# A change to a kernel

A Trainium2 kernel in Tile. Each change is traced through the code before it is run; then its result is given, and at the end why.

## The inputs

From the reference program:

~~~python
D_MODEL = 1024
BATCH = 1
SEQ = 1024
DEPTH = 1
CTX_LEN = 256
GRID_W = 64
D_CONV = 1024
CONV_W = 3
N_Q_HEADS = 8
N_KV_HEADS = 2
HEAD_DIM = 128
GROUP = N_Q_HEADS // N_KV_HEADS
ROPE_THETA = 10000.0
D_FF = 2816
Q_BLOCK = 128
EPS = 1e-6
N_MOD = 9
Q_W = N_Q_HEADS * HEAD_DIM
KV_W = N_KV_HEADS * HEAD_DIM
PIECE_WIDTHS = (D_CONV, D_CONV, D_CONV, Q_W, KV_W, KV_W, 2 * D_MODEL)
D_IN = int(sum(PIECE_WIDTHS))
SPLITS = tuple(int(s) for s in np.cumsum(PIECE_WIDTHS)[:-1])
kernel_name = "hybrid_shortconv_gqa_macaron_dit_layer"
_drawn_inputs = setup_inputs
def setup_inputs(seed: int = 0) -> dict:
    key = jax.random.key(seed)
    ks = jax.random.split(key, 24)
    def nrm(k, shape, scale):
        return jax.random.normal(k, shape, jnp.float32) * scale
    def gain(k, shape):
        return 1.0 + 0.1 * jax.random.normal(k, shape, jnp.float32)
    L = DEPTH
    return {
        "x": nrm(ks[0], (BATCH, SEQ, D_MODEL), 1.0),
        "c": nrm(ks[1], (BATCH, D_MODEL), 1.0),
        "ctx": nrm(ks[2], (BATCH, CTX_LEN, D_MODEL), 1.0),
        "c_ctx": nrm(ks[3], (D_MODEL,), 1.0),
        "w_mod": nrm(ks[4], (L, D_MODEL, N_MOD * D_MODEL), 0.5 * D_MODEL ** -0.5),
        "b_mod": nrm(ks[5], (L, N_MOD * D_MODEL), 0.02),
        "norm1_g": gain(ks[6], (L, D_MODEL)),
        "norm2_g": gain(ks[7], (L, D_MODEL)),
        "norm3_g": gain(ks[8], (L, D_MODEL)),
        "ffn1_w_in": nrm(ks[9], (L, D_MODEL, 2 * D_FF), D_MODEL ** -0.5),
        "ffn1_w_out": nrm(ks[10], (L, D_FF, D_MODEL), D_FF ** -0.5),
        "w_in": nrm(ks[11], (L, D_MODEL, D_IN), D_MODEL ** -0.5),
        "conv_w": nrm(ks[12], (L, CONV_W, D_CONV), CONV_W ** -0.5),
        "q_norm_g": gain(ks[13], (L, HEAD_DIM)),
        "k_norm_g": gain(ks[14], (L, HEAD_DIM)),
        "w_branch_conv": nrm(ks[15], (L, D_CONV, D_MODEL), D_CONV ** -0.5),
        "w_branch_attn": nrm(ks[16], (L, Q_W, D_MODEL), Q_W ** -0.5),
        "w_out": nrm(ks[17], (L, D_MODEL, D_MODEL), D_MODEL ** -0.5),
        "ffn2_w_in": nrm(ks[18], (L, D_MODEL, 2 * D_FF), D_MODEL ** -0.5),
        "ffn2_w_out": nrm(ks[19], (L, D_FF, D_MODEL), D_FF ** -0.5),
        "final_g": gain(ks[20], (D_MODEL,)),
    }
def setup_inputs(seed=0):
    import zlib
    import numpy as np
    out = dict(_drawn_inputs(seed))
    spreads = {}
    factors = {'ctx': 8.0,
     'c_ctx': 5.192,
     'b_mod': 2.722,
     'norm1_g': 3.453,
     'norm3_g': 4.015,
     'q_norm_g': 8.0,
     'k_norm_g': 8.0}
    for name, (base, spread) in spreads.items():
        noise = np.random.default_rng([zlib.crc32(name.encode()), seed]).standard_normal(out[name].shape)
        drawn = base * np.exp(spread * noise) if base else spread * noise
        out[name] = __import__('jax').numpy.asarray(drawn.astype(out[name].dtype))
    for name, factor in factors.items():
        out[name] = (out[name] * factor).astype(out[name].dtype)
    return out
~~~

## The kernel

This version passes the check below. Parts that the changes do not touch are left out, as marked.

~~~python
import math
from contextlib import ExitStack
import concourse.bass as bass
import concourse.tile as tile
from concourse import mybir
from concourse._compat import with_exitstack
from concourse.masks import make_identity
F32 = mybir.dt.float32
F32R = mybir.dt.float32r
I32 = mybir.dt.int32
AF = mybir.ActivationFunctionType
ALU = mybir.AluOpType
AX = mybir.AxisListType
PSUM = bass.MemoryType.PSUM
DRAM = bass.MemoryType.DRAM
P = 128
D = 1024
KD = D // P
L = 1024
CT = 256
FF = 2816
NH = FF // P
HD = 128
NQ = 8
NKV = 2
EPS = 1e-6
SCALE = HD ** -0.5
D_IN = 6656
O_BG, O_CG, O_VC, O_Q, O_K, O_V, O_GC, O_GA = 0, 1024, 2048, 3072, 4096, 4352, 4608, 5632
C0, C1, CC = ("l", 0, 512), ("l", 512, 512), ("c", 0, CT)
A_BUFS = 38
W_BUFS = 4
AHEAD = 2
SIDE_FROM = 6
STEPS = (0, 12, 12, 12, 10, 8, 14)
WAIT = 4
RESIDENT, AH2, AH3 = 2, 5, 6
SLOT = 1024
@with_exitstack
def tile_dit_layer(
    ctx: ExitStack,
    tc: tile.TileContext,
    x: bass.AP,
    c: bass.AP,
    ctxt: bass.AP,
    c_ctx: bass.AP,
    w_mod: bass.AP,
    b_mod: bass.AP,
    norm1_g: bass.AP,
    norm2_g: bass.AP,
    norm3_g: bass.AP,
    ffn1_w_in: bass.AP,
    ffn1_w_out: bass.AP,
    w_in: bass.AP,
    conv_w: bass.AP,
    q_norm_g: bass.AP,
    k_norm_g: bass.AP,
    w_bc: bass.AP,
    w_ba: bass.AP,
    w_out: bass.AP,
    ffn2_w_in: bass.AP,
    ffn2_w_out: bass.AP,
    final_g: bass.AP,
    rope: bass.AP,
    out: bass.AP,
):
    nc = tc.nc
    strict = [False]
    class Engine:
        def __init__(self, engine):
            self.engine = engine
        def __getattr__(self, name):
            def issue(*args, **kw):
                inst = getattr(self.engine, name)(*args, **kw)
                if strict[0]:
                    tc.keep_in_program_order(inst)
                return inst
            return issue
    act, dve, pool, pe, sp = (Engine(e) for e in (nc.scalar, nc.vector, nc.gpsimd, nc.tensor, nc.sync))
    const = ctx.enter_context(tc.tile_pool(name="const", bufs=1))
    apool = ctx.enter_context(tc.tile_pool(name="apool", bufs=A_BUFS))
    wpool = ctx.enter_context(tc.tile_pool(name="wpool", bufs=5))
    tpool = ctx.enter_context(tc.tile_pool(name="tpool", bufs=11))
    spool = ctx.enter_context(tc.tile_pool(name="spool", bufs=4))
    psum = ctx.enter_context(tc.tile_pool(name="psum", bufs=4, space=PSUM))
    dram = ctx.enter_context(tc.tile_pool(name="dram", bufs=1, space=DRAM))
    n_tiles = [0]
    def uniq(s):
        n_tiles[0] += 1
        return f"{s}_{n_tiles[0]}"
    def atile(name, shape=(P, SLOT), dt=F32):
        return apool.tile(list(shape), dt, tag="A", name=uniq(name))
    def ttile(name, n=512, dt=F32):
        t = tpool.tile([P, 512], dt, tag="t", name=uniq(name))
        return t[:, :n]
    def small(name, n, dt=F32):
        return spool.tile([P, n], dt, tag=f"s{n}_{name}", name=uniq(name))
    def ps_s(n=512):
        return psum.tile([P, 512], F32, tag="s", name=uniq("ps"), bufs=5)[:, :n]
    def ps_t(n=512):
        return psum.tile([P, 512], F32, tag="t", name=uniq("pt"), bufs=2)[:, :n]
    def ps_o(n=512):
        return psum.tile([P, 512], F32, tag="o", name=uniq("po"), bufs=1)[:, :n]
    def matmul(out, w, x, start, stop, pinned=False):
        inst = pe.matmul(out, w, x, start=start, stop=stop)
        if pinned:
            tc.keep_in_program_order(inst)
    def transpose(out, in_, pinned=False):
        n = in_.shape[0]
        inst = pe.transpose(out, in_, ident[:n, :n])
        if pinned:
            tc.keep_in_program_order(inst)
    def load(out, in_, pinned=False):
        inst = sp.dma_start(out=out, in_=in_)
        if pinned:
            tc.keep_in_program_order(inst)
    ident = const.tile([P, P], F32, name="ident")
    make_identity(nc, ident[:])
    ones = const.tile([P, 1], F32, name="ones")
    dve.memset(ones[:], 1.0)
    ones_r = const.tile([P, 1], F32R, name="ones_r")
    act.copy(out=ones_r[:], in_=ones[:])
    cols = const.tile([P, P], F32, name="cols")
    bcol = const.tile([P, 72], F32, name="bcol")
    voff, n_vec = {}, [0]
    def load_vectors(group, rows):
        raw = ttile("vraw", P)
        r0 = 0
        for name, v in rows:
            n = v.shape[0] // P
            load(out=raw[r0 : r0 + n, :], in_=v.rearrange("(a b) -> a b", b=P))
            voff[name] = n_vec[0] + r0
            r0 += n
        pv = ps_t(r0)
        transpose(pv, raw[:r0, :])
        dst = bcol[:] if group == "b" else cols[:, n_vec[0] : n_vec[0] + r0]
        dve.tensor_copy(out=dst, in_=pv)
        n_vec[0] += r0 if group != "b" else 0
    load_vectors(0, [("c", c[0]), ("cc", c_ctx), ("g1", norm1_g[0])])
    def col(name, k=0):
        o = voff[name] + k
        return cols[:, o : o + 1]
    silu_c = const.tile([P, 16], F32, name="silu_c")
    act.activation(out=silu_c[:], in_=cols[:, :16], func=AF.Silu)
    modl = const.tile([P, 72], F32, name="modl")
    modc = const.tile([P, 40], F32, name="modc")
    def split(src, hi, lo, lo_eng=None, hi_eng=None):
        if hi_eng is dve:
            dve.tensor_copy(out=hi, in_=src)
        else:
            act.copy(out=hi, in_=src)
        (lo_eng or dve).tensor_sub(out=lo, in0=src, in1=hi.bitcast(F32))
    def load_parts(name, src, pinned=False):
        t = atile(name, (P, 2, 512), F32R)
        raw = t[:, 1].bitcast(F32)
        load(raw, src, pinned)
        split(raw, t[:, 0], t[:, 1])
        return t
    def load_w(src, shape, lo_eng=None, pinned=False):
        raw = wpool.tile([P, SLOT], F32, tag="raw", name=uniq("raw"), bufs=3)
        hi = wpool.tile([P, SLOT], F32R, tag="wh", name=uniq("wh"), bufs=W_BUFS)
        lo = wpool.tile([P, SLOT], F32R, tag="wl", name=uniq("wl"), bufs=W_BUFS)
        a, b = shape
        n = a * b
        v = lambda t: t[:, :n].rearrange("p (a b) -> p a b", a=a)
        load(v(raw), src, pinned)
        split(raw[:, :n], hi[:, :n], lo[:, :n], lo_eng)
        return v(hi), v(lo)
    def load_cols(w, o, lo_eng=None, pinned=False):
        return load_w(w[:, o : o + P].rearrange("(k p) n -> p k n", p=P), (KD, P), lo_eng, pinned)
    def mm3(ps, terms, k0=0, k1=None):
        last = len(terms) - 1
        for i, (wh, wl, xh, xl) in list(enumerate(terms))[k0:k1]:
            matmul(ps, wh, xh, start=(i == 0), stop=False)
            matmul(ps, wh, xl, start=False, stop=False)
            matmul(ps, wl, xh, start=False, stop=(i == last))
    def rsqrt_cols(a, n):
        y = small("rs_y", n)
        t = small("rs_t", n)
        dve.tensor_scalar(
            out=y[:].bitcast(I32), in0=a.bitcast(I32), scalar1=-0.5, scalar2=1597463007.0,
            op0=ALU.mult, op1=ALU.add,
        )
        for _ in range(3):
            dve.scalar_tensor_tensor(out=t[:], in0=y[:], scalar=-0.5, in1=y[:], op0=ALU.mult, op1=ALU.mult)
            dve.tensor_mul(out=t[:], in0=t[:], in1=a)
            dve.scalar_tensor_tensor(out=y[:], in0=t[:], scalar=1.5, in1=y[:], op0=ALU.add, op1=ALU.mult)
        return y
    def rstd_cols(accs, n, dim):
        nt = n // P
        pss = ps_t(nt)
        for j in range(nt):
            for i, acc in enumerate(accs):
                matmul(
                    pss[:, j : j + 1], acc[:, j * P : (j + 1) * P], ones[:], start=(i == 0),
                    stop=(i == len(accs) - 1), pinned=True,
                )
        a = small("rs_a", nt)
        dve.tensor_scalar(out=a[:], in0=pss, scalar1=dim * EPS, scalar2=None, op0=ALU.add)
        return rsqrt_cols(a[:], nt)
    def bcast(y, n):
        pr = ps_t(n)
        for j in range(n // P):
            transpose(pr[:, j * P : (j + 1) * P], y[:, j : j + 1].to_broadcast([P, P]), pinned=True)
        return pr
    def later_mod(m, halves=(0, 1), streams=None):
        if streams is None:
            streams = (0, 1) if m < 5 else (0,)
        for half in halves:
            accs = [ttile(f"macc{v}") for v in streams]
            o = m * D + half * 512
            for k in range(KD):
                raw = ttile("rawm")
                load(out=raw, in_=w_mod[0, k * P : (k + 1) * P, o : o + 512])
                for acc, v in zip(accs, streams):
                    s = silu_c[:, v * 8 + k : v * 8 + k + 1]
                    if v:
                        t = ttile("mprod") if k else acc
                        act.activation(out=t, in_=raw, func=AF.Copy, scale=s)
                        if k:
                            pool.tensor_add(out=acc, in0=acc, in1=t)
                    elif k == 0:
                        dve.tensor_scalar(out=acc, in0=raw, scalar1=s, scalar2=None, op0=ALU.mult)
                    else:
                        dve.scalar_tensor_tensor(out=acc, in0=raw, scalar=s, in1=acc, op0=ALU.mult, op1=ALU.add)
# ... lines 226 to 246 left out
            yield
    def fetch_mod(m, half):
        raws = []
        for kk in range(KD // 2):
            raw = atile("rawm", (P, 2, 512))
            o = m * D + half * 512
            load(out=raw[:], in_=w_mod[0, kk * 256 : (kk + 1) * 256, o : o + 512].rearrange("(a p) n -> p a n", p=P))
            raws.append(raw)
        return raws
    def column_adds(m, half, pm, streams):
        c0 = m * 8 + half * 4
        for i, v in enumerate(streams):
            dve.tensor_add(
                out=(modl, modc)[v][:, c0 : c0 + 4], in0=pm.rearrange("p (k v) -> p v k", v=len(streams))[:, i],
                in1=bcol[:, c0 : c0 + 4],
            )
    def first_mod(m, half, raws):
        sc = silu_c[:].rearrange("p (v k) -> p k v", k=KD)
        pr = ps_s()
# ... lines 266 to 270 left out
        act.copy(out=row[:2], in_=pr[:2])
# ... lines 272 to 276 left out
        yield
    def second_mod(m, half, raws):
        acc = ttile("macc")
        for k in range(KD):
            raw, s = raws[k // 2][:, k % 2], silu_c[:, k : k + 1]
            if k:
                dve.scalar_tensor_tensor(out=acc, in0=raw, scalar=s, in1=acc, op0=ALU.mult, op1=ALU.add)
            else:
                dve.tensor_scalar(out=acc, in0=raw, scalar1=s, scalar2=None, op0=ALU.mult)
            yield
        ah, al = ttile("acch", dt=F32R), ttile("accl", dt=F32R)
        split(acc, ah, al)
        yield
        pr = ps_s()
        matmul(pr[:1], ones_r[:], ah, start=True, stop=False)
        matmul(pr[:1], ones_r[:], al, start=False, stop=True)
        row = ttile("mrow")
        act.copy(out=row[:1], in_=pr[:1])
        yield
        pm = ps_t(4)
        for j in range(4):
            transpose(pm[:, j : j + 1], row[:1, j * P : (j + 1) * P])
        column_adds(m, half, pm, (0,))
        yield
    def norm_gain(name, m, gname):
        g = {}
        for s in "l" if m >= 5 else "lc":
            g[s] = const.tile([P, 8], F32, name=f"{name}_{s}")
            part_gain(g[s], m, gname, s, 0, 8)
        return g
    def part_gain(t, m, gname, s, a, b):
        mod, c0, o = (modl if s == "l" else modc), (m + 1) * 8, voff[gname]
        dve.tensor_scalar(
            out=t[:, a:b], in0=mod[:, c0 + a : c0 + b], scalar1=1.0, scalar2=math.sqrt(D), op0=ALU.add, op1=ALU.mult
        )
        dve.tensor_mul(out=t[:, a:b], in0=t[:, a:b], in1=cols[:, o + a : o + b])
    def half_gate(name, m):
        g = {}
        for s, mod in (("l", modl), ("c", modc)):
            if s == "c" and m >= 5:
                continue
            t = const.tile([P, 8], F32, name=f"{name}_{s}")
            dve.tensor_scalar(out=t[:], in0=mod[:, m * 8 : (m + 1) * 8], scalar1=0.5, scalar2=None, op0=ALU.mult)
            g[s] = t
        return g
    class Latents:
        def __init__(self, name):
            self.name, self.t = name, {}
        def pair(self, k, i):
            if (k, i) not in self.t:
                self.t[k, i] = atile(self.name, (P, 2, 512))
            return self.t[k, i]
        def __call__(self, k, ch):
            s, o, n = ch
            a = o % 512
            return self.pair(k % 4, o // 512)[:, k // 4, a : a + n]
    class Context:
        def __init__(self, name, dt=F32):
            self.t = [atile(name, (P, 4, CT), dt) for _ in range(2)]
        def __call__(self, k, ch=CC):
            return self.t[k // 4][:, k % 4]
    def sum_squares(xs, ch):
        n = ch[2]
        acc, acc2 = ttile("sq_acc", n), ttile("sq_acc2", n)
        for k in range(KD):
            sq = (acc, acc2)[k] if k < 2 else ttile("sq", n)
            act.activation(out=sq, in_=xs(k, ch), func=AF.Square)
            if k >= 2:
                a, eng = ((acc, dve), (acc2, pool))[k % 2]
                eng.tensor_add(out=a, in0=a, in1=sq)
        dve.tensor_add(out=acc, in0=acc, in1=acc2)
        return acc
    def modulated_norm(xs, hh, hl, ch, gain, mod, m):
        s, o, n = ch
        acc = sum_squares(xs, ch)
        yield
        y = rstd_cols([acc], n, D)
        yield
        pr = bcast(y, n)
        for k in range(KD):
            if k:
                yield
            t = ttile("nt", n)
            dve.tensor_mul(out=t, in0=xs(k, ch), in1=pr)
            dve.tensor_scalar(
                out=t, in0=t, scalar1=gain[s][:, k : k + 1], scalar2=mod[s][:, m * 8 + k : m * 8 + k + 1],
# ... lines 363 to 365 left out
        yield
    mods = {"l": modl, "c": modc}
    def run(steps, n=None):
        if n is None:
            for _ in steps:
                pass
        else:
            for _ in range(n):
                next(steps, None)
    def out_pieces(w, js, spare=False):
        ws = {}
        for j in js:
            t = atile("raw") if spare else wpool.tile([P, SLOT], F32, tag="raw", name=uniq("raw"), bufs=3)
            load(t[:], w[j * P : (j + 1) * P, :])
            for half in range(2):
                wt = wpool.tile([P, 2, 512], F32R, tag="wh", name=uniq("wo"), bufs=W_BUFS)
                split(t[:, half * 512 : (half + 1) * 512], wt[:, 0], wt[:, 1])
                ws[j, half] = wt
        return ws
    class Winograd:
        def __init__(self, xs, gain, mod, m, pairs, plain=False, ahead=3, side_from=None):
            self.xs, self.gain, self.mod, self.m, self.plain = xs, gain, mod, m, plain
            self.r = {i: [None] * 4 for i in range(8)}
            self.side_from = side_from
            self.n_ahead, self.side, self.started, self.n_left = ahead, None, [], 0
            self.source, self.ready = self.lefts(pairs, side_from), []
        def keep(self, i, k, src, lo_eng=None):
            t = atile(f"r{i}", (P, 2, 512), F32R)
            split(src, t[:, 0], t[:, 1], lo_eng)
            self.r[i][k] = t
        def modulated(self, out, k, ch, pr):
            dve.tensor_mul(out=out, in0=self.xs(k, ch), in1=pr)
            self.shifted(out, k)
        def shifted(self, out, k):
            act.activation(
                out=out, in_=out, func=AF.Identity, scale=self.gain[:, k : k + 1],
                bias=self.mod[:, self.m * 8 + k : self.m * 8 + k + 1],
            )
        def norm0(self, in_place=False):
            acc = sum_squares(self.xs, C0)
            yield
            y = rstd_cols([acc], 512, D)
            yield
            pr = bcast(y, 512)
            self.h0 = [self.xs.pair(k, 0) if in_place else atile("h0", (P, 2, 512)) for k in range(4)]
            for i in range(2):
                for k in range(4):
# ... lines 413 to 416 left out
        def square(self, d):
            if d == 0:
                self.acc = [ttile("sq_acc")]
            sq = self.acc[0] if d == 0 else ttile("sq")
            act.activation(out=sq, in_=self.xs(d, C1), func=AF.Square)
            if d == KD - 1:
                self.acc.append(sq)
            elif d:
                dve.tensor_add(out=self.acc[0], in0=self.acc[0], in1=sq)
        def norm1(self):
            y = rstd_cols(self.acc, 512, D)
            yield
            pr = bcast(y, 512)
            yield
            t12, t22 = {}, {}
            def scaled(k):
                t22[k] = ttile("h22")
                if self.plain:
                    self.r[0][k] = atile("h12", (P, 2, 512))
                    t12[k] = self.r[0][k][:, 0]
                else:
                    t12[k] = ttile("h12")
                for t, i in ((t12[k], k), (t22[k], k + 4)):
                    dve.tensor_mul(out=t, in0=self.xs(i, C1), in1=pr)
                    self.shifted(t, i)
            scaled(0)
            for k in range(4):
                f, b12, b22 = self.h0[k], t12[k], t22[k]
                t1, t2, t3 = ttile("nt"), ttile("nt"), ttile("nt")
                pool.tensor_sub(out=t1, in0=b12, in1=f[:, 0])
                self.keep(3, k, b22)
                dve.tensor_sub(out=t3, in0=b22, in1=b12)
                if k < 3:
                    scaled(k + 1)
                dve.tensor_sub(out=t2, in0=b22, in1=t1)
                self.keep(7, k, t3)
                self.keep(5, k, t1, pool)
                self.keep(6, k, t2)
                dve.tensor_sub(out=t2, in0=t2, in1=f[:, 1])
                self.keep(4, k, t2, pool)
                yield
        def part_second(self, k):
            t = self.r[0][k]
            h = atile("r0", (P, 2, 512), F32R)
            split(t[:, 0], h[:, 0], h[:, 1])
            self.r[0][k] = h
        def parts(self, k, ch):
            t = self.r[(1, 2, 0, 3)[2 * (ch == C1) + k // 4]][k % 4]
            return t[:, 0], t[:, 1]
        def lefts(self, pairs, side_from):
            def cols(src):
                t = wpool.tile([P, SLOT], F32, tag="raw", name=uniq("raw"), bufs=3)
                load(t[:].rearrange("p (k n) -> p k n", n=P), src.rearrange("(k p) n -> p k n", p=P))
                return t[:, :512], t[:, 512:]
            def parts(src):
                tag = "wh" if self.side_from and 4 <= self.n_left < 8 else "wl"
                self.n_left += 1
                t = wpool.tile([P, 2, 512], F32R, tag=tag, name=uniq(tag), bufs=W_BUFS)
                split(src, t[:, 0], t[:, 1], self.lo_eng)
                return t
            n = self.n_ahead
            for a, _ in pairs[:n]:
                yield from map(parts, cols(a))
            for j, (wa, wb) in enumerate(pairs):
                side = side_from is not None and j >= side_from
                a, b = cols(wa), cols(wb)
                s1, s2, s3 = ttile("s1"), ttile("s2"), ttile("s3")
                pool.tensor_add(out=s1, in0=b[0], in1=b[1])
                pool.tensor_sub(out=s2, in0=s1, in1=a[0])
                pool.tensor_sub(out=s3, in0=a[0], in1=b[0])
                if j >= n:
                    yield from map(parts, a)
                yield parts(s2)
                yield parts(s3)
                if side:
                    yield parts(b[0])
                yield parts(b[1])
                yield parts(s1)
                pool.tensor_sub(out=s2, in0=a[1], in1=s2)
                yield parts(s2)
                if side_from is not None and j == side_from - 1:
                    for wa, wb in pairs[:side_from]:
                        yield from map(parts, cols(wa) + cols(wb))
        def prefetch(self, n, lo_engines=(None, None)):
            while len(self.ready) < n:
                self.lo_eng = lo_engines[len(self.ready) % 2]
                w = next(self.source, None)
                if w is None:
                    break
                self.ready.append(w)
        def left(self):
            self.prefetch(4)
            return self.ready.pop(0)
        def terms(self, ps, w, i, k):
            r = self.r[i][k]
            wh, wl = (w[:, v, k * P : (k + 1) * P] for v in range(2))
            matmul(ps, wh, r[:, 0], start=k == 0, stop=False)
            matmul(ps, wh, r[:, 1], start=False, stop=False)
            matmul(ps, wl, r[:, 0], start=False, stop=k == 3)
        def product(self, i):
            w, ps = self.left(), ps_s()
            for k in range(4):
                self.terms(ps, w, i, k)
            if self.side:
                self.side(i, w)
            return ps
        def first(self):
            u, c = ttile("u"), ttile("c")
            act.copy(out=u, in_=self.product(1))
            dve.tensor_add(out=c, in0=u, in1=self.product(2))
            return u, c
        def start(self, norm):
            for i in range(self.n_ahead):
                t = wpool.tile([P, 2, 512], F32, tag="wh", name=uniq("uc"), bufs=W_BUFS)
                u, c = t[:, 0], t[:, 1]
                act.copy(out=u, in_=self.product(1))
                run(norm, 1)
                dve.tensor_add(out=c, in0=u, in1=self.product(2))
                if i < RESIDENT:
                    self.started.append((u, c))
                else:
                    ucd = dram.tile([P, 2, 512], F32, name=uniq("ucd"))
                    sp.dma_start(out=ucd[:], in_=t[:])
                    self.started.append(ucd)
            run(norm)
        def start_together(self):
            n = self.n_ahead
            ws = [self.ready.pop(0) for _ in range(2 * n)]
            uc = [atile("uc", (P, 2, 512)) for _ in range(n)]
            ps = [ps_s() for _ in range(n)]
            def together(i, js, ps):
                for k in range(4):
                    for j in js:
                        self.terms(ps[j], ws[2 * j + i - 1], i, k)
            for js in ((0, 1), (2, 3)):
                together(1, js, ps)
                yield
                for j in js:
                    act.copy(out=uc[j][:, 0], in_=ps[j])
                yield
            for js in ((0, 1), (2, 3)):
                p2 = {j: ps_s() for j in js}
                together(2, js, p2)
                yield
                for j in js:
                    dve.tensor_add(out=uc[j][:, 1], in0=uc[j][:, 0], in1=p2[j])
                    self.started.append((uc[j][:, 0], uc[j][:, 1]))
                yield
        def fetch(self):
            if self.started and not isinstance(self.started[0], tuple):
                u, c = ttile("u"), ttile("c")
                for i, t in enumerate((u, c)):
                    load(t, self.started[0][:, i])
                self.started[0] = u, c
        def next_first(self):
            if not self.started:
                return self.first()
            self.fetch()
            uc = self.started.pop(0)
            self.fetch()
            return uc
        def second(self, u):
            v, b = ttile("v"), ttile("b")
            dve.tensor_add(out=u, in0=u, in1=self.product(6))
            dve.tensor_add(out=v, in0=u, in1=self.product(7))
            if self.side:
                self.side(0, self.left())
            dve.tensor_sub(out=b, in0=v, in1=self.product(4))
            return v, b
        def third(self, u, v):
            p5 = self.product(5)
            dve.tensor_add(out=v, in0=v, in1=p5)
            dve.tensor_add(out=u, in0=u, in1=p5)
            dve.tensor_add(out=u, in0=u, in1=self.product(3))
            return u, v
        def ffn(self, w_o, gate, last_chunks, after):
            def hidden(a, b, j, ch):
                if j % 2 == 0:
                    t = atile("hid", (P, 2, 512), F32R)
                    g = t[:, 0], t[:, 1]
                else:
                    g = ttile("gh", dt=F32R), ttile("gl", dt=F32R)
                act.activation(out=a, in_=a, func=AF.Silu)
                dve.tensor_mul(out=a, in0=a, in1=b)
                split(a, *g)
                hid[j, ch] = g
            for pr in range(NH // 2):
                hid = {}
                js = (2 * pr, 2 * pr + 1)
                if pr == 0:
                    self.start(self.norm1())
                for j in js:
                    u, c = self.next_first()
                    v, b = self.second(u)
                    hidden(c, b, j, C0)
                    hidden(*self.third(u, v), j, C1)
                ws = out_pieces(w_o, js)
                if pr < NH // 2 - 1:
                    self.prefetch(3)
                for ch in (C0, C1) if pr < NH // 2 - 1 else last_chunks:
                    s, o, n = ch
                    full = (C0, C1)[o // 512]
                    a = o - full[1]
                    for dt in range(KD):
                        po = ps_s(n)
                        c = (dt % 4) * P
                        terms = []
                        for j in (2 * pr, 2 * pr + 1):
                            wt = ws[j, dt // 4]
                            gh, gl = hid[j, full]
                            terms.append((wt[:, 0, c : c + P], wt[:, 1, c : c + P], gh[:, a : a + n], gl[:, a : a + n]))
                        mm3(po, terms)
                        dve.scalar_tensor_tensor(
                            out=xs(dt, ch), in0=po, scalar=gate[:, dt : dt + 1], in1=xs(dt, ch),
                            op0=ALU.mult, op1=ALU.add,
                        )
                        if pr == NH // 2 - 1:
                            after(ch, dt)
    xs, xc = Latents("x"), Context("xc")
    def fetch_tokens(ch):
        s, o, n = ch
        src = x[0] if s == "l" else ctxt[0]
        toks = []
        for j in range(n // P):
            t = atile("xtok")
            load(out=t[:], in_=src[o + j * P : o + (j + 1) * P, :])
            toks.append(t)
        return toks
    def turn_tokens(ch, toks, engines=("dve", "act")):
        s, o, n = ch
        for k in range(KD):
            pt = (ps_o if k % 2 else ps_t)(n)
            for j, t in enumerate(toks):
                transpose(pt[:, j * P : (j + 1) * P], t[:, k * P : (k + 1) * P])
            dst = (xc if s == "c" else xs)(k, ch)
            if engines[k % 2] == "act":
                act.copy(out=dst, in_=pt)
            else:
                dve.tensor_copy(out=dst, in_=pt)
            yield
    strict[0] = True
    load_vectors("b", [("b", b_mod[0])])
    raws10 = fetch_mod(1, 0)
    t0 = fetch_tokens(C0)
    raws00 = fetch_mod(0, 0)
    mod10, mod00 = first_mod(1, 0, raws10), first_mod(0, 0, raws00)
    def column_pairs(w, offsets):
        return [tuple(w[:, o : o + P] for o in ab) for ab in offsets]
    ffn_offsets = [(j * P, FF + j * P) for j in range(NH)]
    gain1 = {s: const.tile([P, 8], F32, name=f"gain1_{s}") for s in "lc"}
    half1 = Winograd(xs, gain1["l"], modl, 0, column_pairs(ffn1_w_in[0], ffn_offsets), ahead=4, side_from=SIDE_FROM)
    def squares(ch, turn):
        accs = [ttile("sq_acc")]
        for k in range(KD):
            run(turn, 1)
            sq = ttile("sq") if k else accs[0]
            act.activation(out=sq, in_=xs(k, ch), func=AF.Square)
            if k == KD - 1:
                accs.append(sq)
            elif k:
                pool.tensor_add(out=accs[0], in0=accs[0], in1=sq)
            yield accs
    run(mod10, 2)
    for accs in squares(C0, turn_tokens(C0, t0, ("dve", "dve"))):
        pass
    run(mod10)
    for s in "lc":
        part_gain(gain1[s], 0, "g1", s, 0, 4)
    half1.prefetch(8, lo_engines=(dve, pool))
    raws11 = fetch_mod(1, 1)
    t1 = fetch_tokens(C1)
    raws01 = fetch_mod(0, 1)
    tx = fetch_tokens(CC)
    run(mod00, 1)
    y = rstd_cols(accs, 512, D)
    run(mod00)
    pr = bcast(y, 512)
    half1.h0 = h0 = [atile("h0", (P, 2, 512)) for _ in range(4)]
    def scaled(k, i):
        dve.tensor_mul(out=h0[k][:, i], in0=xs(k + 4 * i, C0), in1=pr)
    scaled(0, 0)
    scaled(1, 0)
    for k in range(4):
        half1.shifted(h0[k][:, 0], k)
        half1.keep(1, k, h0[k][:, 0])
        if k < 2:
            scaled(k + 2, 0)
    start = half1.start_together()
    run(start, 1)
    mod11, mod01 = second_mod(1, 1, raws11), second_mod(0, 1, raws01)
    for k in range(4):
        scaled(k, 1)
    run(mod11, 8)
    run(start, 3)
    turned = squares(C1, turn_tokens(C1, t1))
    run(mod11, 1)
    run(turned, 2)
    run(mod11, 1)
    for k in range(6):
        accs = next(turned)
        run(mod01, 2 if k < 2 else 1)
    half1.acc = accs
    norm1 = half1.norm1()
    run(mod11)
    part_gain(gain1["l"], 0, "g1", "l", 4, 8)
    run(mod01, 1)
    run(norm1, 1)
    run(mod01)
    for k in range(4):
        half1.shifted(h0[k][:, 1], k + 4)
        half1.keep(2, k, h0[k][:, 1])
    run(norm1, 1)
    run(start, 1)
    run(norm1, 1)
    half1.prefetch(3)
    strict[0] = False
    run(start)
    run(norm1)
    run(turn_tokens(CC, tx))
    load_vectors(1, [
        ("g2", norm2_g[0]), ("g3", norm3_g[0]), ("gf", final_g), ("qg", q_norm_g[0]),
        ("kg", k_norm_g[0]), ("w0", conv_w[0, 0]), ("w1", conv_w[0, 1]), ("w2", conv_w[0, 2]),
    ])
    xd = dram.tile([KD, P, L], F32, name="xd")
    cxd = dram.tile([2, P, 4 * CT], F32, name="cxd")
    hd = dram.tile([NH, P, L], F32, name="hd")
    zd = dram.tile([KD, P, L], F32, name="zd")
    yd = dram.tile([KD, P, L], F32, name="yd")
    gcd = dram.tile([KD, P, L], F32, name="gcd")
    gad = dram.tile([KD, P, L], F32, name="gad")
    for ch in (C0, C1):
        for k in range(KD):
            sp.dma_start(out=xd[k, :, ch[1] : ch[1] + 512], in_=xs(k, ch))
    for i in range(2):
        sp.dma_start(out=cxd[i], in_=xc.t[i][:].rearrange("p a b -> p (a b)"))
    hc = Context("h1ch", F32R), Context("h1cl", F32R)
    normc = modulated_norm(xc, *hc, CC, gain1, mods, 0)
    def all_later_mods():
        yield from later_mod(1, (1,), (1,))
        yield from later_mod(0, (1,), (1,))
        part_gain(gain1["c"], 0, "g1", "c", 4, 8)
        for _ in normc:
            yield
        for m in range(2, 9):
            yield from later_mod(m)
    steps = all_later_mods()
    hid_c = {}
    def side(j, bank=ps_o):
        pc = bank()
        def do(i, w):
# ... lines 767 to 769 left out
            for k in range(4):
                wh, wl = (w[:, v, k * P : (k + 1) * P] for v in range(2))
                xh, xl = hc[0](k0 + k), hc[1](k0 + k)
                matmul(dst, wh, xh, start=k0 + k == 0, stop=False)
                matmul(dst, wh, xl, start=False, stop=False)
                matmul(dst, wl, xh, start=False, stop=k0 + k == 7)
            if i == 4:
                if j % 2 == 0:
                    hid_c[j // 2] = atile("hidc", (P, 4, CT), F32R)
                g = hid_c[j // 2]
                sa = ttile("sa", CT)
                act.activation(out=sa, in_=pc[:, :CT], func=AF.Silu)
                dve.tensor_mul(out=sa, in0=sa, in1=pc[:, CT:])
                split(sa, g[:, 2 * (j % 2)], g[:, 2 * (j % 2) + 1])
        return do
    def spill(a, b, j, ch):
        act.activation(out=a, in_=a, func=AF.Silu)
        dve.tensor_mul(out=a, in0=a, in1=b)
        sp.dma_start(out=hd[j, :, ch[1] : ch[1] + 512], in_=a)
    c_acc = Context("cacc")
    def context_out(j):
        ws = out_pieces(ffn1_w_out[0], (j - 1, j), spare=True)
        half1.prefetch(3)
        g = hid_c.pop(j // 2)
        for d in range(0, KD, 2):
            po = ps_s()
            for e in range(2):
                cc = ((d + e) % 4) * P
                mm3(po[:, e * CT : (e + 1) * CT], [
                    (*(ws[i, d // 4][:, v, cc : cc + P] for v in range(2)), g[:, 2 * (i % 2)], g[:, 2 * (i % 2) + 1])
                    for i in (j - 1, j)
                ])
            acc = c_acc.t[d // 4][:, d % 4 : d % 4 + 2].rearrange("p a b -> p (a b)")
            if j == 1:
                act.copy(out=acc, in_=po)
            else:
                dve.tensor_add(out=acc, in0=acc, in1=po)
    for j in range(NH):
        half1.side = side(j) if j >= SIDE_FROM else None
        u, c = half1.next_first()
        v, b = half1.second(u)
        spill(c, b, j, C0)
        spill(*half1.third(u, v), j, C1)
        run(steps, STEPS[min(j, len(STEPS) - 1)])
        if j == SIDE_FROM - 1:
            for i in range(SIDE_FROM):
                do = side(i, ps_s)
                for step in (1, 2, 0, 4):
                    do(step, half1.left())
                if i % 2:
                    context_out(i)
        elif j >= SIDE_FROM and j % 2:
            context_out(j)
    gate1 = half_gate("gate1", 2)
    for d in range(0, KD, 2):
        t = ttile("cx")
        src = cxd[d // 4, :, (d % 4) * CT : (d % 4 + 2) * CT]
        sp.dma_start(out=t, in_=src)
        for e in range(2):
            te = t[:, e * CT : (e + 1) * CT]
            dve.scalar_tensor_tensor(
                out=te, in0=c_acc(d + e), scalar=gate1["c"][:, d + e : d + e + 1], in1=te, op0=ALU.mult, op1=ALU.add
            )
        sp.dma_start(out=src, in_=t)
    wi = w_in[0]
    mix_offsets = []
    for i in range(KD):
        mix_offsets += [(O_CG + i * P, O_VC + i * P), (O_BG + i * P, O_GC + i * P)]
        if i % 2:
            mix_offsets.append((O_GA + (i - 1) * P, O_GA + i * P))
    xs = Latents("x1")
    mix = Winograd(xs, None, modl, 3, column_pairs(wi, mix_offsets), plain=True, ahead=AH2)
    norms2, norm1, gain2 = mix.norm0(in_place=True), mix.norm1(), {}
    for ch in (C0, C1):
        o = ch[1]
        hs = []
        for j in range(NH):
            hs.append(load_parts("hid", hd[j, :, o : o + 512]))
        for k in range(KD):
            sp.dma_start(out=xs(k, ch), in_=xd[k, :, o : o + 512])
        n_done = 0
        for ds in ((0, 1, 2), (3, 4, 5), (6, 7)):
            ps = {d: ps_s() for d in ds}
            for j0, j1 in ((0, 8), (8, 16), (16, NH)):
                for d in ds:
                    wh, wl = load_w(
                        ffn1_w_out[0][j0 * P : j1 * P, d * P : (d + 1) * P].rearrange("(k p) n -> p k n", p=P),
                        (j1 - j0, P),
                    )
                    for j in range(j0, j1):
                        w, v = wh[:, j - j0], wl[:, j - j0]
                        matmul(ps[d], w, hs[j][:, 0], start=j == 0, stop=False)
                        matmul(ps[d], w, hs[j][:, 1], start=False, stop=False)
# ... lines 863 to 872 left out
            for d in ds:
                dve.scalar_tensor_tensor(
                    out=xs(d, ch), in0=ps[d], scalar=gate1["l"][:, d : d + 1], in1=xs(d, ch),
                    op0=ALU.mult, op1=ALU.add,
                )
                sp.dma_start(out=xd[d, :, o : o + 512], in_=xs(d, ch))
                if ch == C1:
                    mix.square(d)
    mix.prefetch(4)
    mix.start(norm1)
    h_ctx = Context("h2ch", F32R), Context("h2cl", F32R)
    xc = Context("xc2")
    for i in range(2):
        sp.dma_start(out=xc.t[i][:].rearrange("p a b -> p (a b)"), in_=cxd[i])
    normc2 = modulated_norm(xc, h_ctx[0], h_ctx[1], CC, gain2, mods, 3)
    def mixed():
        u, a0 = mix.next_first()
        v, b0 = mix.second(u)
        a1, b1 = mix.third(u, v)
        return (C0, a0, b0), (C1, a1, b1)
    def gate(dst, j, ch, g):
        act.activation(out=g, in_=g, func=AF.Sigmoid)
        sp.dma_start(out=dst[j, :, ch[1] : ch[1] + 512], in_=g)
    for i in range(KD):
        u = atile("u")
# ... lines 898 to 900 left out
        for ch, bg, gc in mixed():
# ... lines 902 to 911 left out
            dve.tensor_mul(out=y, in0=y, in1=bg)
            sp.dma_start(out=yd[i, :, o : o + 512], in_=y)
        if i % 2:
            for ch, g0, g1 in mixed():
# ... lines 916 to 919 left out
    def h_hi(k, ch):
        return h_ctx[0](k) if ch == CC else mix.parts(k, ch)[0]
    def h_lo(k, ch):
        return h_ctx[1](k) if ch == CC else mix.parts(k, ch)[1]
    def load_256(o):
        return [
            load_w(wi[h * 512 : (h + 1) * 512, o : o + 256].rearrange("(k p) n -> p k n", p=P), (4, 256))
            for h in range(2)
        ]
    def proj_256(ps, w, ch, o):
        mm3(ps, [
            (h_hi(k, ch)[:, o : o + P], h_lo(k, ch)[:, o : o + P], w[k // 4][0][:, k % 4], w[k // 4][1][:, k % 4])
            for k in range(KD)
        ])
# ... lines 934 to 937 left out
    def v_tile(kt):
        if kt < 2:
            return v_ctx[:, kt], v_ctx[:, 2 + kt]
        return v_hi[(kt - 2) // 4][:, (kt - 2) % 4], v_lo[(kt - 2) // 4][:, (kt - 2) % 4]
# ... lines 942 to 949 left out
        sp.dma_start(out=rope_t[i][:], in_=rope[i])
# ... lines 951 to 1022 left out
    ys, w_conv = {}, {}
    def conv_weights(*js):
        for j in js:
            w_conv[j] = load_cols(w_bc[0], j * P, pinned=j < 4)
    def conv_inputs(ch):
        ys[ch] = [load_parts("y", yd[k, :, ch[1] : ch[1] + 512], pinned=True) for k in range(KD)]
    before = iter(())
# ... lines 1030 to 1036 left out
        before = h
# ... lines 1038 to 1040 left out
    conv_weights(3)
    def conv_out(js, between=lambda: None):
        for ch in (C0, C1):
            o = ch[1]
            for j in js:
                w = w_conv[j]
                between()
                ps, g = ps_s(), ttile("g")
                mm3(ps, [(w[0][:, k], w[1][:, k], ys[ch][k][:, 0], ys[ch][k][:, 1]) for k in range(KD)])
                sp.dma_start(out=g, in_=gcd[j, :, o : o + 512])
                dve.tensor_mul(out=g, in0=g, in1=ps)
                sp.dma_start(out=zd[j, :, o : o + 512], in_=g)
# ... lines 1053 to 1059 left out
    class Unit:
        def __init__(self, hd, ch):
            self.hd, self.ch, self.g = hd, ch, hd // (NQ // NKV)
        def begin(self):
            o = self.ch[1]
            self.qs = wpool.tile([P, 2, 512], F32R, tag="wl", name=uniq("qs"), bufs=W_BUFS)
            split(q_f[self.hd][:, o : o + 512], self.qs[:, 0], self.qs[:, 1])
            self.pc = atile("pc", (P, 4, CT))
            self.pl = []
            self.rsum = small("rsum", 4)
        def scores(self, qt):
# ... lines 1071 to 1079 left out
            if self.hd == 0 and self.ch[1] == 0 and qt < 2:
                pl = wpool.tile([P, SLOT], F32, tag="raw", name=uniq("pl"), bufs=3)
# ... lines 1082 to 1094 left out
        def turn(self, kt):
            pt = ps_t()
            for qt in range(4):
                src = self.pc[:, qt, kt * P : (kt + 1) * P] if kt < 2 else self.pl[qt][:, (kt - 2) * P : (kt - 1) * P]
                transpose(pt[:, qt * P : (qt + 1) * P], src)
            pts = wpool.tile([P, 2, 512], F32R, tag="wh", name=uniq("pts"), bufs=W_BUFS)
            split(pt, pts[:, 0], pts[:, 1])
            return pts
        def values(self, kt, pts):
            if kt == 0:
                self.po = ps_o()
            po = self.po
            vh, vl = (v[:, self.g * HD : (self.g + 1) * HD] for v in v_tile(kt))
            matmul(po, vh, pts[:, 0], start=(kt == 0), stop=False)
            matmul(po, vh, pts[:, 1], start=False, stop=False)
            matmul(po, vl, pts[:, 0], start=False, stop=(kt == 9))
        def output(self):
            rinv, of = small("rinv", 4), ttile("of")
            if self.ch[1] == 0:
                o_hi[self.hd], o_lo[self.hd] = atile("oh", dt=F32R), atile("ol", dt=F32R)
            dve.reciprocal(out=rinv[:], in_=self.rsum[:])
            pr = ps_t()
            for qt in range(4):
                transpose(pr[:, qt * P : (qt + 1) * P], rinv[:, qt : qt + 1].to_broadcast([P, P]))
            act.copy(out=of, in_=self.po)
            dve.tensor_mul(out=of, in0=of, in1=pr)
            o = self.ch[1]
            split(of, o_hi[self.hd][:, o : o + 512], o_lo[self.hd][:, o : o + 512])
        def second(self):
            turned = {}
            for kt in range(10 + AHEAD):
                if kt < 10:
                    turned[kt] = self.turn(kt)
                if kt >= AHEAD:
                    self.values(kt - AHEAD, turned.pop(kt - AHEAD))
                yield
            self.output()
# ... lines 1132 to 1139 left out
        sp.dma_start(out=ga, in_=gad[j, :, o : o + 512])
        sp.dma_start(out=z, in_=zd[j, :, o : o + 512])
        ps = ps_s()
# ... lines 1143 to 1154 left out
        before = units[units.index(u) - 1].second()
# ... lines 1156 to 1160 left out
    before = units[-1].second()
# ... lines 1162 to 1170 left out
    xs = Latents("x2")
# ... lines 1172 to 1193 left out
    gf = const.tile([P, 8], F32, name="gfin")
# ... lines 1195 to 1221 left out
    def after2(ch, d):
        if ch == last_chunks[1] and d == KD - 1:
            run(finals[0], 1)
        if ch == last_chunks[2] and d == KD // 2:
            run(finals[0])
            run(finals[1], 1)
# ... lines 1228 to 1230 left out
_INS = [
# ... lines 1232 to 1235 left out
_OUTS = [((1, 1024, 1024), "float32")]
def _rope_tables():
    import numpy as np
    n_freq = HD // 4
    inv = (np.float32(10000.0) ** (-np.arange(n_freq, dtype=np.float32) / np.float32(n_freq))).astype(np.float32)
    pos = np.stack([np.arange(L) // 64, np.arange(L) % 64]).astype(np.float32)
    ang = (pos[:, None, :] * inv[None, :, None]).astype(np.float32)
    cos, sin = np.cos(ang), np.sin(ang)
    cs = np.stack([cos, cos], axis=1).reshape(HD, L)
    sn = np.stack([-sin, sin], axis=1).reshape(HD, L)
    t = np.stack([cs, sn]).astype(np.float32).reshape(2, HD, KD, P)
    return np.ascontiguousarray(t.transpose(0, 3, 2, 1))
def kernel(**inputs):
# ... lines 1249 to 1255 left out
    for name in _INS:
        a = _np.ascontiguousarray(inputs[name])
        arrays[f"in_{name}_dram"] = a
        args.append(nc.dram_tensor(f"in_{name}_dram", a.shape, _mybir.dt.from_np(a.dtype), kind="ExternalInput").ap())
    a = _rope_tables()
    arrays["in_rope_dram"] = a
    args.append(nc.dram_tensor("in_rope_dram", a.shape, _mybir.dt.from_np(a.dtype), kind="ExternalInput").ap())
    for i, (shape, dtype) in enumerate(_OUTS):
        dt = _mybir.dt.from_np(_np.dtype(dtype))
        args.append(nc.dram_tensor(f"out_{i}_dram", shape, dt, kind="ExternalOutput").ap())
# ... lines 1266 to 1271 left out
~~~

## The check

Each version is built for the chip and then run in the instruction-level simulator with its race detector on. The run must end, and the outputs must be finite and agree with the reference within bounds. A version can fail by a data race, a semaphore race, a deadlock, NaN or inf, wrong values, a read of memory that it has not written, or a refusal by the build. The simulator fills memory that was never written with NaN and refuses most reads of bytes that still belong to an earlier tile. Tile gives a tile its slot at its first write; tiles of one tag take their slots in the order in which the code first writes them, while other ready work may be reordered; a deadlock over slots is found when the kernel is built. The race detector takes semaphore waits and drains, with what follows from them, as order. Queue order serves between TensorE's matmuls and transposes, except in the row-tile case below; on another engine it does not order a compute instruction's write after an earlier compute instruction's read, whatever the distance. It also counts as data races, when nothing orders them, two engines on one PSUM bank and 32-partition quadrant, reads included; two matmuls from different row tiles of one tiling mode into one bank and quadrant; and two Pool instructions in which different Q7 cores both read or both write the same 16 partitions, the cores being counted from each operand's start partition. A wait on an engine's compute instruction covers its earlier compute instructions. Most reads of SBUF or PSUM bytes last written under another tensor's name are refused, padding included.

## Change 1, to the kernel above

~~~diff
--- before.py
+++ after.py
@@ -34,6 +34,7 @@
 SIDE_FROM = 6
 STEPS = (0, 12, 12, 12, 10, 8, 14)
 WAIT = 4
+AH1, WH = 8, (4, 5, 6, 7, 10, 11, 14, 15)
 RESIDENT, AH2, AH3 = 2, 5, 6
 SLOT = 1024
 @with_exitstack
@@ -468,15 +469,24 @@
                 t = wpool.tile([P, SLOT], F32, tag="raw", name=uniq("raw"), bufs=3)
                 load(t[:].rearrange("p (k n) -> p k n", n=P), src.rearrange("(k p) n -> p k n", p=P))
                 return t[:, :512], t[:, 512:]
+            def half_cols(src, half):
+                t = wpool.tile([P, SLOT], F32, tag="raw", name=uniq("raw"), bufs=3)[:, :512]
+                src = src[half * 512 : (half + 1) * 512]
+                load(t.rearrange("p (k n) -> p k n", n=P), src.rearrange("(k p) n -> p k n", p=P))
+                return t
             def parts(src):
-                tag = "wh" if self.side_from and 4 <= self.n_left < 8 else "wl"
+                tag = "wh" if self.side_from and self.n_left in WH else "wl"
                 self.n_left += 1
                 t = wpool.tile([P, 2, 512], F32R, tag=tag, name=uniq(tag), bufs=W_BUFS)
                 split(src, t[:, 0], t[:, 1], self.lo_eng)
                 return t
             n = self.n_ahead
-            for a, _ in pairs[:n]:
+            m = 4 if self.side_from else n
+            for a, _ in pairs[:m]:
                 yield from map(parts, cols(a))
+            for half in range(2):
+                for a, _ in pairs[m:n]:
+                    yield parts(half_cols(a, half))
             for j, (wa, wb) in enumerate(pairs):
                 side = side_from is not None and j >= side_from
                 a, b = cols(wa), cols(wb)
@@ -535,32 +545,42 @@
                 if i < RESIDENT:
                     self.started.append((u, c))
                 else:
-                    ucd = dram.tile([P, 2, 512], F32, name=uniq("ucd"))
-                    sp.dma_start(out=ucd[:], in_=t[:])
-                    self.started.append(ucd)
+                    self.put_aside(t)
             run(norm)
+        def put_aside(self, t):
+            ucd = dram.tile([P, 2, 512], F32, name=uniq("ucd"))
+            sp.dma_start(out=ucd[:], in_=t[:])
+            self.started.append(ucd)
         def start_together(self):
             n = self.n_ahead
-            ws = [self.ready.pop(0) for _ in range(2 * n)]
-            uc = [atile("uc", (P, 2, 512)) for _ in range(n)]
-            ps = [ps_s() for _ in range(n)]
+            ws = [self.ready.pop(0) for _ in range(8)]
+            ps = [ps_s() for _ in range(4)]
             def together(i, js, ps):
                 for k in range(4):
                     for j in js:
                         self.terms(ps[j], ws[2 * j + i - 1], i, k)
+            uc = {}
             for js in ((0, 1), (2, 3)):
                 together(1, js, ps)
+                for j in js:
+                    uc[j] = atile("uc", (P, 2, 512))
+                    act.copy(out=uc[j][:, 0], in_=ps[j])
                 yield
-                for j in js:
-                    act.copy(out=uc[j][:, 0], in_=ps[j])
+            for j in range(4, n):
+                p1 = self.product(1)
+                uc[j] = atile("uc", (P, 2, 512))
+                act.copy(out=uc[j][:, 0], in_=p1)
                 yield
             for js in ((0, 1), (2, 3)):
                 p2 = {j: ps_s() for j in js}
                 together(2, js, p2)
-                yield
                 for j in js:
                     dve.tensor_add(out=uc[j][:, 1], in0=uc[j][:, 0], in1=p2[j])
                     self.started.append((uc[j][:, 0], uc[j][:, 1]))
+                yield
+            for j in range(4, n):
+                dve.tensor_add(out=uc[j][:, 1], in0=uc[j][:, 0], in1=self.product(2))
+                self.put_aside(uc[j])
                 yield
         def fetch(self):
             if self.started and not isinstance(self.started[0], tuple):
@@ -654,7 +674,6 @@
             else:
                 dve.tensor_copy(out=dst, in_=pt)
             yield
-    strict[0] = True
     load_vectors("b", [("b", b_mod[0])])
     raws10 = fetch_mod(1, 0)
     t0 = fetch_tokens(C0)
@@ -664,7 +683,7 @@
         return [tuple(w[:, o : o + P] for o in ab) for ab in offsets]
     ffn_offsets = [(j * P, FF + j * P) for j in range(NH)]
     gain1 = {s: const.tile([P, 8], F32, name=f"gain1_{s}") for s in "lc"}
-    half1 = Winograd(xs, gain1["l"], modl, 0, column_pairs(ffn1_w_in[0], ffn_offsets), ahead=4, side_from=SIDE_FROM)
+    half1 = Winograd(xs, gain1["l"], modl, 0, column_pairs(ffn1_w_in[0], ffn_offsets), ahead=AH1, side_from=SIDE_FROM)
     def squares(ch, turn):
         accs = [ttile("sq_acc")]
         for k in range(KD):
@@ -685,6 +704,7 @@
     half1.prefetch(8, lo_engines=(dve, pool))
     raws11 = fetch_mod(1, 1)
     t1 = fetch_tokens(C1)
+    half1.prefetch(10)
     raws01 = fetch_mod(0, 1)
     tx = fetch_tokens(CC)
     run(mod00, 1)
@@ -702,12 +722,12 @@
         if k < 2:
             scaled(k + 2, 0)
     start = half1.start_together()
-    run(start, 1)
+    run(start, 2)
     mod11, mod01 = second_mod(1, 1, raws11), second_mod(0, 1, raws01)
     for k in range(4):
         scaled(k, 1)
     run(mod11, 8)
-    run(start, 3)
+    run(start, 2)
     turned = squares(C1, turn_tokens(C1, t1))
     run(mod11, 1)
     run(turned, 2)
@@ -715,6 +735,7 @@
     for k in range(6):
         accs = next(turned)
         run(mod01, 2 if k < 2 else 1)
+    run(start, 2)
     half1.acc = accs
     norm1 = half1.norm1()
     run(mod11)
@@ -728,8 +749,10 @@
     run(norm1, 1)
     run(start, 1)
     run(norm1, 1)
-    half1.prefetch(3)
-    strict[0] = False
+    run(start, 1)
+    for _ in range(3):
+        run(norm1, 1)
+        run(start, 1)
     run(start)
     run(norm1)
     run(turn_tokens(CC, tx))
~~~

### Trace

**Step 1. Hunks, in order.**
- Constants: `AH1, WH = 8, (4, 5, 6, 7, 10, 11, 14, 15)`. `SIDE_FROM` stays 6.
- `lefts`: adds `half_cols` (tag "raw", 3 slots). `parts` picks "wh" or "wl" (4 slots each) through `WH`. Pairs 4..7 are fetched in halves.
- `start`: the DRAM store moves into `put_aside`.
- `start_together`: eight pairs instead of four, `uc` tiles on tag "A" (38 slots), `product(1)` and later `product(2)` per pair for j = 4..7, and four pairs stored to DRAM.
- `strict[0] = True` and its reset are removed.
- `half1` gets `ahead=AH1`. A `prefetch(10)` is added, `prefetch(3)` is dropped, and the `run(start, ...)` calls are redistributed.

**Step 2. Half loads.** `half_cols` takes a 1024x128 source, slices 512 rows and loads [128, 4, 128] into `t[:, :512]`. That equals the two halves that `cols` returns, so half 0 serves product 1 and half 1 product 2. For the other `Winograd` objects printed here, `side_from` is None, so `m` equals `n`, `pairs[m:n]` is empty and the tag stays "wl". Indices are right.

**Step 3. Does the weight order match the pops?** Parts 0..7 are pairs 0..3, two each; `ws[2 * j + i - 1]` gives 0,2,4,6 for i=1 and 1,3,5,7 for i=2. Parts 8..11 are half 0 of pairs 4..7, and parts 12..15 half 1. `product(1)` for j=4..7 pops 8, 9, 10, 11; `product(2)` pops 12, 13, 14, 15. The last pop leaves 16, 17, 18 ready, which is what the dropped `prefetch(3)` would leave. Order is right.

**Step 4. Can the weight slots lock?** "wl" receives 0,1,2,3,8,9,12,13,16,...; "wh" receives 4,5,6,7,10,11,14,15.
- Parts 8 and 9 take the slots of ws[0] and ws[2], free after `together(1, (0, 1), ps)`.
- Parts 10 and 11 take those of ws[4] and ws[6].
- Parts 12 and 13 follow products on 8 and 9; parts 14 and 15 follow 10 and 11.
- Parts 16 and 17 take ws[1] and ws[3], released by `together(2, (0, 1), p2)`.

`half1.prefetch(10)` writes 8 and 9 in the code before the products that free their slots. With the strict order gone, other ready work may pass the waiting splits. No cycle is seen here.

**Step 5. The "A" slots.** At the first `uc` writes: x half 0 takes 4, raws11 4, t1 4, raws01 4, tx 2, h0 4, r1 4, together 26; four uc make 30. After raws11 goes and uc 4, 5 and x half 1 come, the count is 32. t1 and raws01 go, and uc 6, 7 and r2 come: 30. The copies to `xd` need only x, so x half 0 can leave: 26. `norm1` adds five per k while h0[k] leaves, and one `uc` leaves with each `put_aside`. Going into k=2 the count is about 33, plus 5 is 38, before x half 1 tiles leave too. The `put_aside` releases need only r2 and weights 12..15, not later "A" tiles. No cycle is found.

**Step 6. The "t" slots.** `fetch` now holds `u, c` for the next set-aside pair: at j=5 the live tiles may be u5, c5, u6, c6, v5, b5, two macc and three s tiles, 11 in 11 slots. Those of pair 5 can be spilled without the later s tiles, because product 4 uses a part already made. The inner lines of `later_mod` are left out; nothing printed forms a cycle.

**Step 7. PSUM and the store.** `together` keeps four "s" banks of five; each is drained by `act.copy` in the same trip. The products for j=4..7 take one bank each. `put_aside` reads `t[:]` after both halves are written: half 0 by `act.copy`, half 1 by the `tensor_add`. The tracked dependencies cover the store and the later `load(t, self.started[0][:, i])`. Engines and memories are legal: a vector add takes one PSUM input and one SBUF input.

**Step 8. Does removing strict order lose a needed wait?** `keep_in_program_order` governs the schedule, and Tile adds semaphores for tile dependencies. The removed lines carry no wait of their own, so no race follows.

**Step 9. Who consumes the started pairs, with SIDE_FROM = 6?** The main loop is:

`half1.side = side(j) if j >= SIDE_FROM else None`
`u, c = half1.next_first()`

`next_first` begins `if not self.started: return self.first()`. `first` runs `product(1)` and `product(2)`, and `product` ends with `if self.side: self.side(i, w)`. The question is whether that call still occurs for every j >= 6.

Before the change four pairs were started: j=0..3 popped them, and j=6 reached `first`, so the side got i=1 and i=2. Now eight are started. At j=6 `self.started` still holds pairs 6 and 7, so `next_first` pops one and returns without any product. The same holds at j=7. At j=8 the list is empty and `first` runs again.

**Step 10. Were those side calls made elsewhere?** Their product 1 and 2 weights were consumed in `start_together`, when `self.side` was None from the constructor and `hc` did not yet exist. The catch-up loop is `for i in range(SIDE_FROM)`, i.e. 0..5. The source's catch-up is `pairs[:side_from]`, also 0..5. So pairs 6 and 7 get neither path.

**Step 11. What does the context product read at j=6?** `pc = bank()` is a fresh "o" tile. The steps (1, 2, 0, 4) in the catch-up receive wa's two halves, then wb's two halves. The lines choosing `dst` and `k0` are left out, but the four steps fill both halves, and `start=k0 + k == 0`, `stop=k0 + k == 7` show two steps per half. At j=6 only i=0 (from `second`, `self.side(0, self.left())`) and i=4 (from `product(4)`) arrive; these carry wb, the half multiplied in as `pc[:, CT:]`. Products 6, 7, 5 and 3 also call the side, but with weights of s2, s3, s1 and s2', which cannot stand for wa's context product, and the steps listed for a complete job exclude them.

Then at i == 4: `act.activation(out=sa, in_=pc[:, :CT], func=AF.Silu)`. Columns 0..255 were never written under this tile. The single "o" bank earlier held the tiles of `turn_tokens` (odd k), so its bytes belong to earlier tiles. The Trainium skill's page "PSUM — Partial Sum Buffer" says `first_mm` clears bits over the bank, not data, so the wb matmuls write only their own columns. The read is refused.

**Step 12. Weighing.** Steps 2 to 8 close without a build-time cycle or race, the slot counts in steps 5 and 6 being the tightest. Step 9 is certain on every schedule: j=6 skips the two side calls and the Silu reads an unwritten half bank. Were the stale bytes accepted, the context hidden values would be wrong, but the refusal comes first. The forecast is a read of bytes not written under this tile, with a build deadlock over slots as the lesser possibility.

Verdict before the run: it reads memory that it has not written, or goes out of bounds (chance of passing: 3 in 100).

### Result

The version read memory that it had not written, or went out of bounds.

~~~text
RuntimeError: Attempt to read data for psum tensor po_498_2524 (id: 108) accessed memory that's potentially conflicting with
  - po_224_967 (line 104, id: 54)
~~~

## Trying a fix

Steps 9 to 11 found this: po_498_2524 (id 108) is the side's "o" tile at j=6, and po_224_967 (line 104, id 54) an earlier tile of that bank. A repair must give pairs 6 and 7 complete context jobs; SIDE_FROM = 8 does so and keeps eight started pairs.

~~~diff
--- before.py
+++ after.py
@@ -32,5 +32,5 @@
 W_BUFS = 4
 AHEAD = 2
-SIDE_FROM = 6
+SIDE_FROM = 8
 STEPS = (0, 12, 12, 12, 10, 8, 14)
 WAIT = 4
~~~

Pairs 0 to 7 now go through the catch-up at j=7 with all four weights, and from j=8 `first` calls the side for products 1 and 2, so both halves of `pc` are written. `lefts` uses the same bound, so its weights stay aligned. The number of `steps` is unchanged. The risk is a new slot order around the longer catch-up on tags "A", "t" and "wh"; its peak counts do not grow, so a pass is likely. Chance of passing: 85 in 100.

The patched version passed the check.

The run confirms that `SIDE_FROM = 8` removes the refusal and that the whole program passes; the patched version was not run on a chip. The patch cures the fault, since every started pair now gets its full context job. It gives up the side work of pairs 6 and 7 in the main loop: their columns are loaded and split again for the catch-up. That the peak slot counts do not grow is not counted in the try; the pass shows only that no deadlock arose. No other printed place needs mending, as `mix` sets no side.

## Why change 1 failed

The deciding rule is the kernel's own: a pair's context job needs products 1 and 2 worked while `self.side` is set, or a place in the catch-up. Before the change the started pairs (4) were fewer than `SIDE_FROM` (6), so each pair had one or the other.

The refusal rule is the check's. A chip would be harmed (not run): the skill's PSUM page says that `first_mm` clears bits, not data, so the Silu would take old values.

The trace in hindsight. The forecast was right. Step 9 decided it, and steps 10 and 11 follow it to the unwritten columns; these hold.

Recounted: "A" slots 26, 30, 32, 30, 26; eleven "t" tiles; pops 8..11, then 12..15.

Step 11 rests partly on the left-out lines of `do`, as it says, and so does the try where it says that both halves of `pc` are written. The message names neither `j=6` nor `turn_tokens`: both are inferred from the "po" names that `ps_o` gives and from the order of the code. Step 6 leaves part of `later_mod` unseen, and step 8 assumes what `keep_in_program_order` governs. The failing program was built, so the slot doubts of steps 4 to 6 did not stop it; the patched version shares the slot scheme and ran to the end, with no race reported.

To carry over. When a change computes more items ahead of a loop, compare the new count with the index at which side work hooked to those same products begins, and check that each item is either hooked or in the catch-up.
